# A change to a kernel

A Trainium2 kernel in raw Bass. Each change is traced through the code before it is run; then its result is given, and at the end why.

## The inputs

From the reference program:

~~~python
D_MODEL = 1024
BATCH = 1
SEQ = 1024
DEPTH = 1
MIX_WIDTH = D_MODEL // 2
HG_KEY_DIM = 128
HG_HEADS = MIX_WIDTH // HG_KEY_DIM
HG_VAL_DIM = MIX_WIDTH // HG_HEADS
HG_KEY_WIDTH = HG_HEADS * HG_KEY_DIM
HG_WIDTH = HG_HEADS * HG_VAL_DIM
HG_CHUNK = 64
DIFF_HEAD_DIM = 64
DIFF_HEADS = MIX_WIDTH // (2 * DIFF_HEAD_DIM)
DIFF_QK_WIDTH = DIFF_HEADS * 2 * DIFF_HEAD_DIM
DIFF_V_WIDTH = DIFF_HEADS * 2 * DIFF_HEAD_DIM
Q_BLOCK = 128
IN_WIDTH = 2 * HG_KEY_WIDTH + 2 * HG_WIDTH + 2 * DIFF_QK_WIDTH + 2 * DIFF_V_WIDTH + 2 * D_MODEL
RMS_EPS = 1e-6
kernel_name = "hybrid_hgrn2_diffattn_gated_block"
_drawn_inputs = setup_inputs
def setup_inputs(seed: int = 0) -> dict:
    key = jax.random.key(seed)
    ks = jax.random.split(key, 20)
    f32 = jnp.float32
    n = lambda k, shape, s: jax.random.normal(k, shape, f32) * s
    return {
        "x": n(ks[0], (BATCH, SEQ, D_MODEL), 1.0),
        "c": n(ks[1], (BATCH, D_MODEL), 1.0),
        "w_ada": n(ks[2], (DEPTH, D_MODEL, 3 * D_MODEL), D_MODEL ** -0.5),
        "b_ada": n(ks[3], (DEPTH, 3 * D_MODEL), 0.01),
        "g_pre": 1.0 + n(ks[4], (DEPTH, D_MODEL), 0.02),
        "g_post": 1.0 + n(ks[5], (DEPTH, D_MODEL), 0.02),
        "w_in": n(ks[6], (DEPTH, D_MODEL, IN_WIDTH), D_MODEL ** -0.5),
        "lb_logits": n(ks[7], (DEPTH + 1, HG_KEY_WIDTH), 0.5),
        "hg_norm_gain": 1.0 + n(ks[8], (DEPTH, HG_WIDTH), 0.02),
        "lambda_q1": n(ks[9], (DEPTH, DIFF_HEAD_DIM), 0.1),
        "lambda_k1": n(ks[10], (DEPTH, DIFF_HEAD_DIM), 0.1),
        "lambda_q2": n(ks[11], (DEPTH, DIFF_HEAD_DIM), 0.1),
        "lambda_k2": n(ks[12], (DEPTH, DIFF_HEAD_DIM), 0.1),
        "diff_norm_gain": 1.0 + n(ks[13], (DEPTH, DIFF_V_WIDTH), 0.02),
        "w_branch_a": n(ks[14], (DEPTH, HG_WIDTH, D_MODEL), HG_WIDTH ** -0.5),
        "w_branch_b": n(ks[15], (DEPTH, DIFF_V_WIDTH, D_MODEL), DIFF_V_WIDTH ** -0.5),
        "w_out": n(ks[16], (DEPTH, D_MODEL, D_MODEL), D_MODEL ** -0.5),
    }
def setup_inputs(seed=0):
    import zlib
    import numpy as np
    out = dict(_drawn_inputs(seed))
    spreads = {}
    factors = {'b_ada': 3.826,
     'g_pre': 3.243,
     'g_post': 13.595,
     'hg_norm_gain': 31.342,
     'lambda_q1': 27.691,
     'lambda_k1': 41.558,
     'lambda_k2': 37.352,
     'diff_norm_gain': 38.007,
     'lambda_q2': 8.0}
    for name, (base, spread) in spreads.items():
        noise = np.random.default_rng([zlib.crc32(name.encode()), seed]).standard_normal(out[name].shape)
        drawn = base * np.exp(spread * noise) if base else spread * noise
        out[name] = __import__('jax').numpy.asarray(drawn.astype(out[name].dtype))
    for name, factor in factors.items():
        out[name] = (out[name] * factor).astype(out[name].dtype)
    return out
~~~

## The kernel

This version passes the check below. Parts that the changes do not touch are left out, as marked.

~~~python
from contextlib import ExitStack
import numpy as np
import concourse.bass as bass
from concourse import mybir
ALU = mybir.AluOpType
ACT = mybir.ActivationFunctionType
AX_X = mybir.AxisListType.X
F32 = mybir.dt.float32
F32R = mybir.dt.float32r
I32 = mybir.dt.int32
P = 128
D = 1024
S = 1024
KT = D // P
NT = S // P
HALF = 512
HEADS = 4
MIX = 512
LEVELS = [1, 2, 4, 8, 16, 32, 64]
EPS = 1e-6
LAM_INIT = 0.8 - 0.6 * 1.0
NEG = -1e30
BIG = 2.0 ** 64
DOWN = 2.0 ** -8
UP = 2.0 ** 16
RS = 2.0 ** -12
OVER = P / (RS * 2.0 ** 128)
RS_HALF = 2.0 ** -6
SCRATCH = 1024
BASE = {"q": 0, "f": 512, "i": 1024, "hg": 1536, "dq": 2048, "dk": 2560, "dv": 3072, "dg": 3584,
        "ma": 4096, "mb": 5120}
PAIRS = [("f", "q"), ("i", "hg"), ("dv", "dq"), ("dk", "dg")]
GROUPS = 4 * (HEADS + 2)
PROD = 7
STEPS = GROUPS * PROD
ROUND = 4 * PROD
M1, M2, M6, M5, M7, M3, M4 = range(PROD)
COPIED = (M1, M6, M5, M4)
ADDED = (M2, M7, M3)
def tile_of(g, j):
    r, pair = divmod(g, 4)
    if r < HEADS:
        return PAIRS[pair][j], r
    return ("ma" if r == HEADS else "mb"), 2 * pair + j
def at_product(r, kind_pair, x):
    return PROD * (4 * r + kind_pair) + x
def use(n):
    return n - 6
def slot(v):
    return v % 4 if v < 8 else (v - 8) % 3
def ring_at(v):
    return v - 3 if v < 11 else v - 2
def high_on_act(g):
    return g >= 2
def act_highs(v):
    return v - use(2 * PROD)
def pool_highs(v):
    return v
def act_reads(n):
    return sum((m % PROD) in COPIED for m in range(n + 1))
def dve_reads(n):
    return sum((m % PROD) in ADDED for m in range(2 * PROD, n + 1))
SLOTS = 2 * STEPS
ROUND_SLOTS = 2 * ROUND
ROWS = [7, 6, 5, 4, 3, 2, 1, 0]
QK_AT = [2, 7, 12, 17, 22, 27, 32, 36]
EXP_AT = [4, 9, 14, 19, 24, 29, 34, 37]
COMB_AT = [6, 11, 16, 21, 26, 31, 35, 39]
TR_AT = [(8, 9), (13, 14), (18, 19), (23, 24), (28,), (33,), (37,), (41,)]
PV_AT = [11, 16, 21, 26, 30, 35, 39, 43]
DVT_AT = (0, 3)
SSB_AT = (34, 50)
CLIPB_AT, SQB_AT, OVERB_AT, ROOTB_AT, FINB_AT = (30, 45), (31, 46), (42, 51), (45, 53), (46, 54)
GATEB_AT, MULB_AT = (10, 13), (11, 14)
F_AT = (10, 13)
LEV_AT = [18, 23, 28, 32, 37, 41, 45, 48]
VT_AT, KT_AT, ST_AT, O_AT, SSA_AT = (21, 26), (50, 51), (53, 54), (56, 57), (61, 63)
CLIPA_AT, SQA_AT, OVERA_AT, ROOTA_AT, FINA_AT = (58, 59), (59, 60), (63, 70), (73, 73), (75, 76)
GATEA_AT, MULA_AT = (25, 28), (26, 29)
GATEA_0, MULA_0 = (30, 33), (31, 34)
SUM_HIGH_AT = {16: M6, 20: M5, 24: M7, 28: M4}
SUM_LOW_AT = {17: M6, 21: M5, 26: M7, 30: M4}
EVICT_AT = {19: (2, 0), 23: (2, 1), 27: (3, 0), 29: (3, 1)}
Y_LOW_POOL = [0, 2, 4]
PIECES = [(0, 2), (2, 4), (4, 8)]
def units(m):
    out = []
    for h in range(HEADS):
        s = m - ROUND_SLOTS * (h + 1)
        for name, at in (("dvt", DVT_AT), ("ssb", SSB_AT)):
            out += [(name, h, z) for z in range(2) if s == at[z]]
        for p, i in enumerate(ROWS):
            if s == PV_AT[p]:
                out.append(("pv", h, i))
            if s == QK_AT[p]:
                out.append(("qk", h, i))
            out += [("tr", h, 2 * i + half) for half, at in enumerate(TR_AT[p]) if s == at]
    for h in range(HEADS):
        s = m - ROUND_SLOTS * h
        if s in LEV_AT:
            out.append(("lev", h, LEV_AT.index(s)))
        for name, at in (("vt", VT_AT), ("kt", KT_AT), ("st", ST_AT), ("o", O_AT), ("ssa", SSA_AT)):
            out += [(name, h, z) for z in range(2) if s == at[z]]
    return out
def attention(m, at):
    return [(h, z) for h in range(HEADS) for z in range(len(at)) if m == ROUND_SLOTS * (h + 1) + at[z]]
def recurrence(m, at, first=None):
    return [(h, z) for h in range(HEADS) for z in range(len(at))
            if m == ROUND_SLOTS * h + (first if first and h == 0 else at)[z]]
ORDER = [u for m in range(SLOTS) for u in units(m)]
AT = {u: n for n, u in enumerate(ORDER)}
BANK_Y = {"ssa": "act", "pv": "act", "kt": "act", "o": "act", "lev": "dve", "st": "dve"}
BANK_X = {"tr": "act", "vt": "act", "dvt": "act", "ssb": "act"}
def row_no(h, i):
    return NT * h + NT - 1 - i
def before(u, names):
    return sum(x[0] in names for x in ORDER[:AT[u]])
def y_act(u):
    return before(u, [k for k, e in BANK_Y.items() if e == "act"])
def y_dve(u):
    return before(u, [k for k, e in BANK_Y.items() if e == "dve"])
def x_act(u):
    return before(u, list(BANK_X))
Y_ALL_ACT = sum(BANK_Y.get(u[0]) == "act" for u in ORDER)
Y_ALL_DVE = sum(BANK_Y.get(u[0]) == "dve" for u in ORDER)
X_ALL = sum(u[0] in BANK_X for u in ORDER)
def tr_count(rows):
    h, p = divmod(rows, NT)
    return 12 * h + p + min(p, 4)
def build(nc, x, c, w_ada, b_ada, g_pre, g_post, w_in, lb_logits, hg_norm_gain, lambda_q1, lambda_k1,
          lambda_q2, lambda_k2, diff_norm_gain, w_branch_a, w_branch_b, w_out, out):
    ctx = ExitStack()
    with ctx:
        BLOCK = 4096
        START = SCRATCH + 128
        def block_at(name, at, n=1, dt=F32, shape=None):
            return nc.alloc_sbuf_tensor_at(name, shape or [P, int(n * 1024)], dt, offset=START + int(at * BLOCK))
# ... lines 138 to 140 left out
        ADA_AT = [[8 + kk / 2 for kk in range(KT)], [12 + kk / 2 for kk in range(KT)],
                  [4 + kk for kk in range(KT)]]
        ada = [[block_at(f"ada{p}_{kk}", ADA_AT[p][kk], (b - a) / 4) for kk in range(KT)]
               for p, (a, b) in enumerate(PIECES)]
        acc = block_at("acc", 36, 2)
        sq_x = block_at("sq_x", 38)
        x_in = block_at("x_in", 20, 8)
# ... lines 148 to 179 left out
        Y_AT = [36, 38, 40, 41, 43, 37, 39, 42]
# ... lines 181 to 190 left out
        WO_RAW = [24, 25, 26, 27, 12, 13, 14, 15]
        WO_HI = [0, 1, 2, 3, 4, 5, 6, 7]
# ... lines 193 to 200 left out
        def small(name, n, dt=F32):
            t = nc.alloc_sbuf_tensor_at(name, [P, n], dt, offset=small_at[0])
            small_at[0] += 4 * ((n + 7) // 8 * 8)
            return t
        ident = small("ident", P)
        causal = small("causal", P)
        ones = small("ones", P)
# ... lines 208 to 210 left out
        def col(n):
            used[0] += n
            return cols[:, used[0] - n:used[0]]
        c_col, b_mod, b_gate = col(KT), col(2 * KT), col(KT)
        pre_col, post_col = col(KT), col(KT)
        gain_a, gain_b, lb_raw = col(HEADS), col(HEADS), col(2 * HEADS)
        VECS = used[0]
        vec_cols = cols[:, 0:VECS]
        c_sig, c_silu, gate_col = col(KT), col(KT), col(KT)
# ... lines 220 to 227 left out
        ss_o, r_o, t_o = col(NT), col(NT), col(1)
        assert used[0] <= 256
        o_dram = [nc.dram_tensor(f"o_kept{b}", [HEADS, P, S], F32).ap() for b in "ab"]
        pj = [ctx.enter_context(nc.psum_tensor(f"pj{n}", [P, HALF], F32)) for n in range(2)]
        sp = ctx.enter_context(nc.psum_tensor("sp", [P, 2, 1024], F32))
        bx = ctx.enter_context(nc.psum_tensor("bx", [P, HALF], F32))
        by = ctx.enter_context(nc.psum_tensor("by", [P, HALF], F32))
        def sem(name):
            return ctx.enter_context(nc.semaphore(name))
        s_small = sem("s_small")
        s_vect = sem("s_vect")
        s_vec = sem("s_vec")
        s_lam = sem("s_lam")
        s_xl = [sem(f"s_xl{n}") for n in range(NT)]
        s_ada = [[sem(f"s_ada{p}_{kk}") for kk in range(KT // 2)] for p in range(2)]
        s_const = sem("s_const")
        s_sigc = sem("s_sigc")
# ... lines 245 to 248 left out
        s_rsq = sem("s_rsq")
        s_xna, s_xnb = sem("s_xna"), sem("s_xnb")
        s_xtr = sem("s_xtr")
        s_xt = sem("s_xt")
        s_acc = sem("s_acc")
        s_modp = sem("s_modp")
        s_mod = sem("s_mod")
        s_lb = sem("s_lb")
        s_gain = sem("s_gain")
        s_dv = sem("s_dv")
        s_b, s_bh, s_bl = sem("s_b"), sem("s_bh"), sem("s_bl")
# ... lines 260 to 266 left out
        s_wlo = sem("s_wlo")
        s_first = sem("s_first")
        s_proj = sem("s_proj")
# ... lines 270 to 326 left out
        mod_bank = sp[:, 1, HALF:2 * HALF]
        br_banks = [by, bx, sp[:, 1, 0:HALF], sp[:, 1, HALF:2 * HALF]]
        first_banks = [[by[:, :], bx[:, :]], [pj[0][:, :], pj[1][:, :]],
                       [sp[:, 0, 0:HALF], sp[:, 0, HALF:2 * HALF]], [sp[:, 1, 0:HALF], mod_bank]]
        XT_BANKS = [0, 1, 2, 3, 4, 5, 6, 0, 4, 5, 6, 4, 5, 6, 4, 5]
        xt_bank = [[first_banks[j][th] for th in range(2) for j in range(4)][n] for n in XT_BANKS]
        def part(t, n):
            return t[:, n * HALF:(n + 1) * HALF]
        def home(g, j, half):
            name, n = tile_of(g, j)
            buf = {"f": f, "q": q, "i": stage, "hg": gate_a, "dq": dq, "dk": dk, "dv": stage, "dg": gate_b,
                   "ma": y[n % KT], "mb": sb[n % KT]}[name]
            return part(buf, half)
        def y_free(eng, e):
            eng.wait_ge(s_unit["o"], 2 * HEADS)
            if e == 4:
                eng.wait_ge(s_unit["dvt"], 2 * HEADS)
            elif e == 5:
                eng.wait_ge(s_unit["ssa"], 2 * HEADS)
            elif e in (3, 7):
                eng.wait_ge(s_oah, 2 * HEADS)
        @block.sync
        def _(sp_):
            def load_w(g):
                for m in range(4):
                    j, kh = divmod(m, 2)
                    name, n = tile_of(g, j)
                    base = BASE[name] + P * n
                    sp_.dma_start(w_raw[g % 2][m][:, :].rearrange("p (k n) -> p k n", k=4),
                                  w_in_v[:, 4 * kh:4 * kh + 4, base:base + P]).then_inc(s_wq[g % 2][m], 16)
            def load_wb(m):
                b, mm = divmod(m, KT)
                if m >= 2:
                    sp_.wait_ge(s_wblo, m - 1)
                src = (w_branch_a if b == 0 else w_branch_b)[0].rearrange("(k p) n -> p k n", p=P)
                sp_.dma_start(wb_raw[m % 2][:, :].rearrange("p (k n) -> p k n", k=HEADS),
                              src[:, :, mm * P:(mm + 1) * P]).then_inc(s_wb[m % 2], 16)
            def load_half(g, kh):
                for j in range(2):
                    name, n = tile_of(g, j)
                    base = BASE[name] + P * n
                    sp_.dma_start(w_raw[g][2 * j + kh][:, :].rearrange("p (k n) -> p k n", k=4),
                                  w_in_v[:, 4 * kh:4 * kh + 4, base:base + P]).then_inc(s_wq[g][2 * j + kh], 16)
            w_mod = w_ada[0, :, 0:2 * D].rearrange("k (z f) -> k z f", z=2)
            for half in range(2):
                for t in range(4 * half, 4 * half + 4):
                    sp_.dma_start(x_in[:, t * D:(t + 1) * D], x_v[t * P:(t + 1) * P, :]).then_inc(s_xl[t], 16)
                load_half(half, 0)
            for p, (a, b) in enumerate(PIECES):
                for kk in range(KT):
                    if p == 2 and kk == 0:
                        sp_.wait_ge(s_acc, KT)
                    sp_.dma_start(ada[p][kk][:, :].rearrange("p (z f) -> p z f", z=2),
                                  w_mod[kk * P:(kk + 1) * P, :, a * P:b * P]).then_inc(s_ada[p % 2][kk // 2], 16)
            for half in range(2):
                load_half(half, 1)
            for n, t in enumerate((lambda_q1, lambda_k1, lambda_q2, lambda_k2)):
                sp_.dma_start(lam_in[:, n, :], t.to_broadcast([P, 64])).then_inc(s_lam, 16)
            for g in range(2, GROUPS):
                sp_.wait_ge(s_wlo, 6 if g == 2 else use(PROD * (g - 1)))
                load_w(g)
                if g == 3:
                    sp_.wait_ge(s_bl, 16)
                    sp_.wait_ge(s_t4, 1)
                    sp_.wait_ge(s_t3, 1)
# ... lines 392 to 403 left out
            for b in range(2):
                sp_.wait_ge(s_kept[b], 16 * HEADS)
            sp_.wait_ge(s_wlo, use(PROD * (GROUPS - 1)))
            load_wb(0)
            load_wb(1)
            sp_.wait_ge(s_proj, use(STEPS - PROD + M1) + 1)
            for h in range(HEADS):
                sp_.dma_start(o_raw[0][h][:, :], o_dram[0][h]).then_inc(s_or[0], 16)
            sp_.wait_ge(s_proj, use(STEPS - PROD + M5) + 1)
            for h in range(HEADS):
                sp_.dma_start(o_raw[1][h][:, :], o_dram[1][h]).then_inc(s_or[1], 16)
# ... lines 415 to 438 left out
        N_IDENT = 10 + 1
        N_CONST = 10 + 2 + 6 + 6
        @block.gpsimd
        def _(pool):
            def select(view, pattern, base, mult, fill, op=ALU.is_ge):
                pool.affine_select(out=view, in_=view, compare_op=op, fill=fill, base=base,
                                   pattern=pattern, channel_multiplier=mult).then_inc(s_const, 1)
                done[0] += 1
# ... lines 447 to 459 left out
            def combine(dst, a, b, op):
                if sums[0]:
                    pool.wait_ge(s_wsum, sums[0])
                pool.tensor_tensor(dst[:, :], a[:, :], b[:, :], op).then_inc(s_wsum, 1)
                sums[0] += 1
                pool.wait_ge(s_wsum, sums[0])
            def ring_free(v):
                if v >= 4:
                    pool.wait_ge(s_proj, ring_at(v))
            def high(v, raw):
                pool.tensor_copy(w_hi[slot(v)][:, :], raw[:, :]).then_inc(s_whi, 1)
            def low(v, g, raw):
                if high_on_act(g):
                    pool.wait_ge(s_whj, act_highs(v) + 1)
                else:
                    pool.wait_ge(s_whi, pool_highs(v) + 1)
                pool.tensor_tensor(w_lo[slot(v)][:, :], raw[:, :], w_hi[slot(v)][:, :].bitcast(F32),
                                   ALU.subtract).then_inc(s_wlo, 1)
            def split(v, g, raw):
                if not high_on_act(g):
                    high(v, raw)
                low(v, g, raw)
            def first_sum(g):
                for e in (0, 2):
                    pool.wait_ge(s_wq[g % 2][e], 16 * (g // 2 + 1))
                combine(w_raw[g % 2][2], w_raw[g % 2][0], w_raw[g % 2][2], ALU.subtract)
# ... lines 486 to 523 left out
            def wb_low(m):
                z = m % 2
                if m < 2:
                    pool.wait_ge(s_kept[0], 16 * HEADS)
                pool.wait_ge(s_wbhi, m + 1)
                pool.tensor_tensor(wb_lo[z][:, :], wb_raw[z][:, :], wb_hi[z][:, :].bitcast(F32),
                                   ALU.subtract).then_inc(s_wblo, 1)
            def wo_low(kk):
                pool.wait_ge(s_wohi, kk + 1)
                pool.tensor_tensor(wo_lo[kk][:, :], wo_raw[kk][:, :], wo_hi[kk][:, :].bitcast(F32),
                                   ALU.subtract).then_inc(s_wolo, 1)
            def y_low(m):
                pool.wait_ge(s_yhi, m + 1)
                pool.tensor_tensor(y_lo[m][:, :], y[m][:, :], y_hi[m][:, :].bitcast(F32), ALU.subtract).then_inc(s_ylop, 1)
# ... lines 538 to 549 left out
        def _(pe):
            def unit(u):
# ... lines 552 to 640 left out
                last.then_inc(s_unit[name], 1)
            pe.wait_ge(s_const, N_IDENT)
            pe.wait_ge(s_small, 7 * 16)
            pe.transpose(mod_bank[:, 0:VECS], vec_rows[0:VECS, :], ident[0:VECS, 0:VECS]).then_inc(s_vect, 1)
            def x_block(n):
                half, kk = divmod(n, KT)
                if n == 0:
                    pe.wait_ge(s_xna, 4)
                elif n == KT:
                    pe.wait_ge(s_xnb, 4)
                if n == 7:
                    pe.wait_ge(s_xt, 1)
                elif n >= 8:
                    pe.wait_ge(s_xt, n - 3 if n < 11 else n - 2)
                for t in range(4):
                    last = pe.transpose(xt_bank[n][:, t * P:(t + 1) * P],
                                        x_in[:, (4 * half + t) * D + kk * P:(4 * half + t) * D + (kk + 1) * P], ident[:, :])
                last.then_inc(s_xtr, 1)
            def mod_columns(p):
                a, b = PIECES[p]
                pe.wait_ge(s_acc, KT * (p + 1))
                if p:
                    pe.wait_ge(s_mod, p)
                for z in range(2):
                    for e in range(a, b):
                        c0 = 2 * P * a + z * P * (b - a) + P * (e - a)
                        last = pe.matmul(mod_bank[:, KT * z + e:KT * z + e + 1], acc[:, c0:c0 + P], ones[:, 0:1],
                                         start=True, stop=True)
                last.then_inc(s_modp, 1)
            def first_product(j, kh, th, kk):
                ks = slice(kk * P, (kk + 1) * P)
                v = 4 * kh + j
                bank, wh, wl = first_banks[j][th], w_hi[slot(v)][:, ks], w_lo[slot(v)][:, ks]
                m = ((M1, M7), (M2, M3))[kh][th]
                first, last = kh == 0 and kk == 0, kh == 1 and kk == 3
                pe.matmul(bank, wh, part(b_hi[m], kk), start=first, stop=False, skip_group_check=True)
                pe.matmul(bank, wh, part(b_lo[m], kk), start=False, stop=False, skip_group_check=True)
                return pe.matmul(bank, wl, part(b_hi[m], kk), start=False, stop=last, skip_group_check=True)
            for n in range(KT):
                x_block(n)
            pe.wait_ge(s_const, N_CONST)
            pe.wait_ge(s_vec, 1)
            mod_columns(0)
            pe.wait_ge(s_xt, KT)
            for _ in range(2):
                pe.matmul(first_banks[3][0], ident[:, :], sc[:, 0:HALF], start=True, stop=True)
            for kk in range(4):
                pe.wait_ge(s_bl, kk + 1)
                for j in range(4):
                    if kk == 0:
                        pe.wait_ge(s_wlo, j + 1)
                    first_product(j, 0, 0, kk)
                if kk == 0:
                    mod_columns(1)
                elif kk < 3:
                    for n in range(4):
                        x_block(KT + 4 * (kk - 1) + n)
            mod_columns(2)
            pe.wait_ge(s_xt, 2 * KT)
            for j in range(4):
                if j == 3:
                    pe.wait_ge(s_mod, len(PIECES))
                for kk in range(4):
                    if j == 0:
                        pe.wait_ge(s_bl, 4 + kk + 1)
                    last = first_product(j, 0, 1, kk)
                last.then_inc(s_proj, 1)
            for j, th in ((0, 0), (1, 0), (0, 1), (1, 1)):
                pe.wait_ge(s_wlo, 5 + j)
                for kk in range(4):
                    if j == 0:
                        pe.wait_ge(s_bl, 8 + 4 * th + kk + 1)
                    last = first_product(j, 1, th, kk)
                last.then_inc(s_proj if th else s_first, 1)
            for n in range(16):
                if n < PROD * 2:
                    for u in units(2 * PROD + n):
                        unit(u)
                j, th, kk = 2 + n // 8, n // 4 % 2, n % 4
                if n % 8 == 0:
                    pe.wait_ge(s_wlo, 5 + j)
                last = first_product(j, 1, th, kk)
                if kk == 3:
                    last.then_inc(s_proj if th else s_first, 1)
            def product(n, half):
                g, m = divmod(n, PROD)
                v = use(n)
                if half == 0:
# ... lines 729 to 732 left out
                    else:
                        pe.wait_ge(s_pjd, dve_reads(n - 2))
                    pe.wait_ge(s_wlo, v + 1)
                    if g == 2 and m in (M6, M5, M7, M4):
                        pe.wait_ge(s_blo[m], 1)
# ... lines 738 to 816 left out
        def _(act):
# ... lines 818 to 822 left out
            def square(t):
                act.wait_ge(s_xl[t], 16)
                if t:
                    act.wait_ge(s_ssx, t)
                act.activation(sq_x[:, :], x_in[:, t * D:(t + 1) * D], ACT.Square,
                               accum_out=ss_x[:, t:t + 1]).then_inc(s_ssx, 1)
            def root(half):
                act.wait_ge(s_rx, half + 1)
                r = r_x[:, 4 * half:4 * half + 4]
                act.activation(r, r, ACT.Sqrt, scale=RS_HALF * RS_HALF).then_inc(s_rsq, 1)
            def scale_x(t):
                x_t = x_in[:, t * D:(t + 1) * D]
                act.activation(x_t, x_t, ACT.Copy, scale=r_x[:, t:t + 1]).then_inc(s_xnb, 1)
            def x_out(n):
                half, kk = divmod(n, KT)
                act.wait_ge(s_xtr, n + 1)
                act.activation(part(xq[kk // 4][half], kk % 4), xt_bank[n], ACT.Copy).then_inc(s_xt, 1)
            HI_OF = ((M1, M7), (M2, M3))
            def affine(e):
                kh, th, kk = e // 8, e // 4 % 2, e % 4
                t = part(xq[kh][th], kk)
                act.wait_ge(s_xt, KT * th + 4 * kh + kk + 1)
                act.activation(t, t, ACT.Identity, scale=mod_s[:, 4 * kh + kk:4 * kh + kk + 1],
                               bias=mod_b[:, 4 * kh + kk:4 * kh + kk + 1]).then_inc(s_b, 1)
            def block_high(e):
                kh, th, kk = e // 8, e // 4 % 2, e % 4
                act.wait_ge(s_b, e + 1)
                act.activation(part(b_hi[HI_OF[kh][th]], kk), part(xq[kh][th], kk), ACT.Copy).then_inc(s_bh, 1)
            def blocks(e0, e1):
                affine(e0)
                for e in range(e0 + 1, e1):
                    affine(e)
                    block_high(e - 1)
                block_high(e1 - 1)
            square(0)
            square(1)
            act.wait_ge(s_vec, 1)
            act.activation(c_sig, c_col, ACT.Sigmoid).then_inc(s_sigc, 1)
            act.wait_ge(s_lb, 1)
            act.activation(lb, lb_diff, ACT.Sigmoid).then_inc(s_sigc, 1)
            act.activation(one_less_lb, lb_diff, ACT.Sigmoid, scale=-1.0).then_inc(s_sigc, 1)
            square(2)
            square(3)
            root(0)
            for t in range(4, NT):
                square(t)
            root(1)
            act.wait_ge(s_rsq, 2)
            for n in range(4):
                x_out(n)
            scale_x(4)
            x_out(4)
            x_out(5)
            scale_x(5)
            x_out(6)
            x_out(7)
            act.wait_ge(s_mod, 1)
            blocks(0, 2)
            scale_x(6)
            scale_x(7)
            act.wait_ge(s_mod, 2)
            blocks(2, 4)
            for n in range(KT, KT + 4):
                x_out(n)
            blocks(4, 5)
            for n in range(KT + 4, 2 * KT):
                x_out(n)
            blocks(5, 8)
            act.wait_ge(s_mod, 3)
            blocks(8, 16)
            def first_out(j, th):
                if th:
                    act.wait_ge(s_proj, 5 + j)
                else:
                    act.wait_ge(s_first, j + 1)
                act.activation(part((f, q, stage, gate_a)[j], th), first_banks[j][th], ACT.Copy).then_inc(s_pja, 1)
            def sum_high(m, raw):
                act.activation(b_hi[m][:, :], raw[:, :], ACT.Copy).then_inc(s_bhi[m], 1)
            def event(n):
                g, m = divmod(n, PROD)
                r = g // 4
                if m not in COPIED:
                    return
                act.wait_ge(s_proj, use(n) + 1)
                bank = pj[n % 2]
                if m == M1:
# ... lines 909 to 939 left out
            def gate_sig(gate, half):
                if gates[0]:
                    act.wait_ge(s_gm, gates[0])
                act.activation(sig[:, :], part(gate, half), ACT.Sigmoid).then_inc(s_gs, 1)
                gates[0] += 1
# ... lines 945 to 964 left out
            def merge_gate(g, m, j, half):
                if m == M4:
                    act.wait_ge(s_pja, act_reads(PROD * g + m))
                else:
                    act.wait_ge(s_pjd, dve_reads(PROD * g + m))
                act.activation(home(g, j, half), home(g, j, half), ACT.Sigmoid).then_inc(s_ms, 1)
# ... lines 971 to 1038 left out
            def o_high(b):
                act.wait_ge(s_or[b], 16 * HEADS)
                act.wait_ge(s_proj, use(STEPS - PROD + (M2 if b == 0 else M7)) + 1)
                for h in range(HEADS):
                    act.activation(o_hi[b][:, h * S:(h + 1) * S], o_raw[b][h][:, :], ACT.Copy).then_inc(s_ohi[b], 1)
            def wb_high(m):
                z = m % 2
                act.wait_ge(s_wb[z], 16 * (m // 2 + 1))
                if m >= 2:
                    act.wait_ge(s_unit["br"], 2 * (m - 1))
                act.activation(wb_hi[z][:, :], wb_raw[z][:, :], ACT.Copy).then_inc(s_wbhi, 1)
# ... lines 1050 to 1126 left out
            def wo_high(kk):
                act.wait_ge(s_wo[kk], 16)
                if kk == 4:
                    act.wait_ge(s_unit["br"], 16)
                act.activation(wo_hi[kk][:, :], wo_raw[kk][:, :], ACT.Copy).then_inc(s_wohi, 1)
# ... lines 1132 to 1148 left out
            def root_o(t):
                act.wait_ge(s_ro, t + 1)
                act.activation(r_o[:, t:t + 1], r_o[:, t:t + 1], ACT.Sqrt, scale=RS_HALF * RS_HALF).then_inc(s_rsqo, 1)
            for t in range(NT - 1):
                act.wait_ge(s_y2, t + 1)
# ... lines 1154 to 1157 left out
            for n in range(2):
                act.wait_ge(s_y2, NT + n)
                act.wait_ge(s_y2s, NT - 1 + n)
                act.activation(sq_o[:, 0:HALF], sp[:, 1, n * HALF:(n + 1) * HALF], ACT.Square,
                               accum_out=(ss_o[:, NT - 1:NT], t_o)[n]).then_inc(s_y2s, 1)
            root_o(NT - 1)
        @block.vector
        def _(dve):
            seq = [0]
            def then(ins):
                seq[0] += 1
                ins.then_inc(s_dv, 1)
                dve.wait_ge(s_dv, seq[0])
            dve.wait_ge(s_vect, 1)
            dve.tensor_copy(vec_cols, mod_bank[:, 0:VECS]).then_inc(s_vec, 1)
            dve.wait_ge(s_vec, 1)
            dve.tensor_tensor(lb_diff, lb_raw[:, 0:HEADS], lb_raw[:, HEADS:2 * HEADS], ALU.subtract).then_inc(s_lb, 1)
            dve.wait_ge(s_sigc, 1)
            then(dve.tensor_tensor(c_silu, c_col, c_sig, ALU.mult))
            dve.tensor_scalar(gain_a, gain_a, RS_HALF, None, ALU.mult)
            dve.tensor_scalar(gain_b, gain_b, (1.0 - LAM_INIT) * RS_HALF, None, ALU.mult).then_inc(s_gain, 1)
            def norm(half):
                dve.wait_ge(s_ssx, 4 * half + 4)
                ts = slice(4 * half, 4 * half + 4)
                then(dve.tensor_scalar(ss_x[:, ts], ss_x[:, ts], RS / D, EPS * RS, ALU.mult, ALU.add))
                dve.reciprocal(r_x[:, ts], ss_x[:, ts]).then_inc(s_rx, 1)
            def scale_x(t):
                x_t = x_in[:, t * D:(t + 1) * D]
                dve.tensor_scalar(x_t, x_t, r_x[:, t:t + 1], None, ALU.mult).then_inc(s_xna, 1)
            def add_ada(p, kk):
                a, b = PIECES[p]
                part_acc = acc[:, 2 * P * a:2 * P * b]
                if kk % 2 == 0:
                    dve.wait_ge(s_ada[p % 2][kk // 2], 64 if p == 2 else 32)
                if kk == 0:
                    dve.tensor_scalar(part_acc, ada[p][kk][:, :], c_silu[:, 0:1], None, ALU.mult).then_inc(s_acc, 1)
                else:
                    dve.wait_ge(s_acc, KT * p + kk)
                    dve.scalar_tensor_tensor(out=part_acc, in0=ada[p][kk][:, :], scalar=c_silu[:, kk:kk + 1], in1=part_acc,
                                             op0=ALU.mult, op1=ALU.add).then_inc(s_acc, 1)
            def mod_piece(p):
                a, b = PIECES[p]
                dve.wait_ge(s_modp, p + 1)
                psum = mod_bank[:, 0:2 * KT].rearrange("p (z e) -> p z e", z=2)
                then(dve.tensor_tensor(mod_both[:, :, a:b], psum[:, :, a:b], b_both[:, :, a:b], ALU.add))
                dve.scalar_tensor_tensor(out=mod_s[:, a:b], in0=mod_1[:, a:b], scalar=1.0, in1=pre_col[:, a:b], op0=ALU.add,
                                         op1=ALU.mult).then_inc(s_mod, 1)
            LO_OF = ((M1, M7), (M2, M3))
            def block_low(e):
                kh, th, kk = e // 8, e // 4 % 2, e % 4
                m = LO_OF[kh][th]
                dve.wait_ge(s_bh, e + 1)
                dve.tensor_tensor(part(b_lo[m], kk), part(xq[kh][th], kk), part(b_hi[m], kk).bitcast(F32),
                                  ALU.subtract).then_inc(s_bl, 1)
            norm(0)
            dve.wait_ge(s_rsq, 1)
            for t in range(4):
                scale_x(t)
            norm(1)
            for kk in range(KT):
                add_ada(0, kk)
            add_ada(1, 0)
            add_ada(1, 1)
            mod_piece(0)
            add_ada(1, 2)
            add_ada(1, 3)
            block_low(0)
            add_ada(1, 4)
            add_ada(1, 5)
            block_low(1)
            add_ada(1, 6)
            add_ada(1, 7)
            add_ada(2, 0)
            mod_piece(1)
            add_ada(2, 1)
            block_low(2)
            add_ada(2, 2)
            block_low(3)
            add_ada(2, 3)
            add_ada(2, 4)
            add_ada(2, 5)
            block_low(4)
            add_ada(2, 6)
            add_ada(2, 7)
            mod_piece(2)
            for e in range(5, 8):
                block_low(e)
            for kk in range(4):
                dve.tensor_tensor(part(b_raw[M5], kk), part(xq[0][1], kk), part(xq[0][0], kk), ALU.subtract).then_inc(s_t1, 1)
                block_low(8 + kk)
# ... lines 1248 to 1253 left out
            dve.tensor_tensor(b_raw[M4][:, :], xq[1][0][:, :], b_raw[M6][:, :], ALU.subtract).then_inc(s_t4, 1)
            dve.wait_ge(s_proj, 4)
            dve.tensor_tensor(b_raw[M7][:, :], xq[1][1][:, :], xq[0][1][:, :], ALU.subtract).then_inc(s_t3, 1)
            def sum_low(m, raw):
                dve.wait_ge(s_bhi[m], 1)
                dve.tensor_tensor(b_lo[m][:, :], raw[:, :], b_hi[m][:, :].bitcast(F32), ALU.subtract).then_inc(s_blo[m], 1)
            dve.wait_ge(s_gain, 1)
            dve.wait_ge(s_sigc, 3)
            dve.wait_ge(s_const, N_CONST)
            def event(n):
                g, m = divmod(n, PROD)
# ... lines 1265 to 1300 left out
            def gate_mul(gate, half):
                gates[0] += 1
                dve.wait_ge(s_gs, gates[0])
                dve.tensor_tensor(part(gate, half), part(gate, half), sig[:, :], ALU.mult).then_inc(s_gm, 1)
            fs = {1: f[:, :], 2: f2[:, :], 4: f[:, 0:256], 8: f[:, 256:384], 16: f[:, 384:448], 32: f[:, 448:480],
                  64: f64_, 128: f128_}
            def update(g):
                pairs = fs[g].rearrange("p (b s) -> p b s", s=2)
                qv = q[:, :].rearrange("p (b s j) -> p b s j", s=2, j=g)[:, :, 1, :]
                kv = k[:, :].rearrange("p (b s j) -> p b s j", s=2, j=g)[:, :, 0, :]
                shape = [P, 512 // g, g]
                dve.tensor_tensor(qv, qv, pairs[:, :, 0:1].to_broadcast(shape), ALU.mult)
                dve.tensor_tensor(kv, kv, pairs[:, :, 1:2].to_broadcast(shape), ALU.mult).then_inc(s_upd, 1)
# ... lines 1314 to 1373 left out
            def clip_a(h, n):
                dve.wait_ge(s_ya, y_act(("o", h, n)) + 1)
                dve.tensor_scalar(part(k, n), part(oa, n), BIG, -BIG, ALU.min, ALU.max).then_inc(s_clipa, 1)
            def clip_b(h, e):
                dve.wait_ge(s_ya, y_act(("pv", h, 0 if e else 4)) + 1)
                if e == 0:
                    dve.wait_ge(s_gm, gates[0])
                if e == 0 and h:
                    dve.wait_ge(s_obh, 2 * h)
                dve.tensor_scalar((sig, p1)[e][:, 0:HALF], part(ob, 1 - e), BIG, -BIG, ALU.min, ALU.max).then_inc(s_clipb, 1)
            def over(buf, done):
                then(dve.reciprocal(buf, buf))
                dve.scalar_tensor_tensor(out=buf, in0=buf, scalar=OVER, in1=buf, op0=ALU.is_gt, op1=ALU.mult).then_inc(done, 1)
            def combine(h, i):
                w, pair = (i + 1) * P, 2 * (i % 2)
                dve.wait_ge(s_exp, 2 * row_no(h, i) + 2)
                then(dve.reciprocal(rden[:, 0:2], den[:, pair:pair + 2]))
                then(dve.tensor_scalar(p1[:, 0:w], p1[:, 0:w], rden[:, 1:2], neg_lam, ALU.mult, ALU.mult))
                dve.scalar_tensor_tensor(out=p0[i % 2][:, 0:w], in0=p0[i % 2][:, 0:w], scalar=rden[:, 0:1], in1=p1[:, 0:w],
                                         op0=ALU.mult, op1=ALU.add).then_inc(s_comb, 1)
            def finish(o, root, gain, gate, done):
                then(dve.tensor_tensor(o, o, root, ALU.mult))
                dve.scalar_tensor_tensor(out=o, in0=o, scalar=gain, in1=gate, op0=ALU.mult, op1=ALU.mult).then_inc(done, 1)
            def o_low(b):
                for h in range(HEADS):
                    dve.wait_ge(s_ohi[b], h + 1)
                    if h == 0:
                        dve.wait_ge(s_proj, use(STEPS - PROD + (M6 if b == 0 else M3)) + 1)
                    cut = slice(h * S, (h + 1) * S)
                    dve.tensor_tensor(o_lo[b][:, cut], o_raw[b][h][:, :], o_hi[b][:, cut].bitcast(F32),
                                      ALU.subtract).then_inc(s_olo[b], 1)
# ... lines 1405 to 1462 left out
            def y_low(m):
                dve.wait_ge(s_yhi, m + 1)
                dve.tensor_tensor(y_lo[m][:, :], y[m][:, :], y_hi[m][:, :].bitcast(F32),
                                  ALU.subtract).then_inc(s_ylo, 1)
# ... lines 1467 to 1485 left out
            def norm_o(t):
                if t == NT - 1:
                    dve.wait_ge(s_y2s, NT + 1)
                    then(dve.tensor_tensor(ss_o[:, t:t + 1], ss_o[:, t:t + 1], t_o, ALU.add))
                else:
                    dve.wait_ge(s_y2s, t + 1)
                then(dve.tensor_scalar(ss_o[:, t:t + 1], ss_o[:, t:t + 1], RS / D, EPS * RS, ALU.mult, ALU.add))
                dve.reciprocal(r_o[:, t:t + 1], ss_o[:, t:t + 1]).then_inc(s_ro, 1)
                dve.wait_ge(s_rsqo, t + 1)
# ... lines 1495 to 1514 left out
_INS = ["x", "c", "w_ada", "b_ada", "g_pre", "g_post", "w_in", "lb_logits", "hg_norm_gain", "lambda_q1", "lambda_k1",
        "lambda_q2", "lambda_k2", "diff_norm_gain", "w_branch_a", "w_branch_b", "w_out"]
def kernel(**inputs):
# ... lines 1518 to 1521 left out
    for name in _INS:
        a = np.ascontiguousarray(inputs[name])
        arrays[f"in_{name}"] = a
        args.append(nc.dram_tensor(f"in_{name}", a.shape, mybir.dt.from_np(a.dtype), kind="ExternalInput").ap())
    out = nc.dram_tensor("out_x", inputs["x"].shape, F32, kind="ExternalOutput").ap()
# ... lines 1527 to 1530 left out
~~~

## The check

Each version is built for the chip and then run in the instruction-level simulator with its race detector on. The run must end, and the outputs must be finite and agree with the reference within bounds. A version can fail by a data race, a semaphore race, a deadlock, NaN or inf, wrong values, a read of memory that it has not written, or a refusal by the build. The simulator fills memory that was never written with NaN and refuses most reads of bytes that still belong to an earlier tile.

## Change 1, to the kernel above

~~~diff
--- before.py
+++ after.py
@@ -83,6 +83,8 @@
 EVICT_AT = {19: (2, 0), 23: (2, 1), 27: (3, 0), 29: (3, 1)}
 Y_LOW_POOL = [0, 2, 4]
 PIECES = [(0, 2), (2, 4), (4, 8)]
+DIRECT = [[4, 5, 6, 7], [0, 1, 2, 3]]
+ADDS = [4, 8, 16]
 def units(m):
     out = []
     for h in range(HEADS):
@@ -328,7 +330,7 @@
         br_banks = [by, bx, sp[:, 1, 0:HALF], sp[:, 1, HALF:2 * HALF]]
         first_banks = [[by[:, :], bx[:, :]], [pj[0][:, :], pj[1][:, :]],
                        [sp[:, 0, 0:HALF], sp[:, 0, HALF:2 * HALF]], [sp[:, 1, 0:HALF], mod_bank]]
-        XT_BANKS = [0, 1, 2, 3, 4, 5, 6, 0, 4, 5, 6, 4, 5, 6, 4, 5]
+        XT_BANKS = [0, 1, 2, 3, 4, 5, 6, 0, 6, 4, 5, 6, 6, 6, 6, 6]
         xt_bank = [[first_banks[j][th] for th in range(2) for j in range(4)][n] for n in XT_BANKS]
         def part(t, n):
             return t[:, n * HALF:(n + 1) * HALF]
@@ -368,16 +370,22 @@
                     sp_.dma_start(w_raw[g][2 * j + kh][:, :].rearrange("p (k n) -> p k n", k=4),
                                   w_in_v[:, 4 * kh:4 * kh + 4, base:base + P]).then_inc(s_wq[g][2 * j + kh], 16)
             w_mod = w_ada[0, :, 0:2 * D].rearrange("k (z f) -> k z f", z=2)
-            for half in range(2):
+            def load_x(half):
                 for t in range(4 * half, 4 * half + 4):
                     sp_.dma_start(x_in[:, t * D:(t + 1) * D], x_v[t * P:(t + 1) * P, :]).then_inc(s_xl[t], 16)
-                load_half(half, 0)
-            for p, (a, b) in enumerate(PIECES):
+            def load_piece(p):
+                a, b = PIECES[p]
                 for kk in range(KT):
-                    if p == 2 and kk == 0:
-                        sp_.wait_ge(s_acc, KT)
                     sp_.dma_start(ada[p][kk][:, :].rearrange("p (z f) -> p z f", z=2),
                                   w_mod[kk * P:(kk + 1) * P, :, a * P:b * P]).then_inc(s_ada[p % 2][kk // 2], 16)
+            load_x(0)
+            load_half(0, 0)
+            load_piece(0)
+            load_half(1, 0)
+            load_piece(1)
+            load_x(1)
+            sp_.wait_ge(s_modp, 1)
+            load_piece(2)
             for half in range(2):
                 load_half(half, 1)
             for n, t in enumerate((lambda_q1, lambda_k1, lambda_q2, lambda_k2)):
@@ -644,28 +652,38 @@
             pe.transpose(mod_bank[:, 0:VECS], vec_rows[0:VECS, :], ident[0:VECS, 0:VECS]).then_inc(s_vect, 1)
             def x_block(n):
                 half, kk = divmod(n, KT)
-                if n == 0:
-                    pe.wait_ge(s_xna, 4)
-                elif n == KT:
-                    pe.wait_ge(s_xnb, 4)
+                if n == KT:
+                    pe.wait_ge(s_xna, 6)
+                    pe.wait_ge(s_xnb, 2)
                 if n == 7:
                     pe.wait_ge(s_xt, 1)
-                elif n >= 8:
-                    pe.wait_ge(s_xt, n - 3 if n < 11 else n - 2)
+                elif n == 11:
+                    pe.wait_ge(s_xt, 9)
+                elif n >= 12:
+                    pe.wait_ge(s_xt, n)
                 for t in range(4):
                     last = pe.transpose(xt_bank[n][:, t * P:(t + 1) * P],
                                         x_in[:, (4 * half + t) * D + kk * P:(4 * half + t) * D + (kk + 1) * P], ident[:, :])
                 last.then_inc(s_xtr, 1)
+            def mod_direct(p, kk):
+                a, b = PIECES[p]
+                pe.wait_ge(s_ada[p][kk // 2], 32)
+                for z in range(2):
+                    for e in range(a, b):
+                        c0 = z * P * (b - a) + P * (e - a)
+                        last = pe.matmul(mod_bank[:, KT * z + e:KT * z + e + 1], ada[p][kk][:, c0:c0 + P], c_silu[:, kk:kk + 1],
+                                         start=(p == 0 and kk == DIRECT[p][0] and z == 0 and e == a), stop=False, skip_group_check=True)
+                return last
             def mod_columns(p):
                 a, b = PIECES[p]
-                pe.wait_ge(s_acc, KT * (p + 1))
-                if p:
+                pe.wait_ge(s_acc, ADDS[p])
+                if p == 2:
                     pe.wait_ge(s_mod, p)
                 for z in range(2):
                     for e in range(a, b):
                         c0 = 2 * P * a + z * P * (b - a) + P * (e - a)
                         last = pe.matmul(mod_bank[:, KT * z + e:KT * z + e + 1], acc[:, c0:c0 + P], ones[:, 0:1],
-                                         start=True, stop=True)
+                                         start=(p == 2), stop=True, skip_group_check=True)
                 last.then_inc(s_modp, 1)
             def first_product(j, kh, th, kk):
                 ks = slice(kk * P, (kk + 1) * P)
@@ -676,14 +694,28 @@
                 pe.matmul(bank, wh, part(b_hi[m], kk), start=first, stop=False, skip_group_check=True)
                 pe.matmul(bank, wh, part(b_lo[m], kk), start=False, stop=False, skip_group_check=True)
                 return pe.matmul(bank, wl, part(b_hi[m], kk), start=False, stop=last, skip_group_check=True)
-            for n in range(KT):
-                x_block(n)
-            pe.wait_ge(s_const, N_CONST)
-            pe.wait_ge(s_vec, 1)
-            mod_columns(0)
-            pe.wait_ge(s_xt, KT)
             for _ in range(2):
                 pe.matmul(first_banks[3][0], ident[:, :], sc[:, 0:HALF], start=True, stop=True)
+            for t in range(4):
+                if t == 3:
+                    pe.wait_ge(s_xnb, 1)
+                else:
+                    pe.wait_ge(s_xna, t + 1)
+                for n in range(KT - 1):
+                    last = pe.transpose(xt_bank[n][:, t * P:(t + 1) * P], x_in[:, t * D + n * P:t * D + (n + 1) * P], ident[:, :])
+                    if t == 3:
+                        last.then_inc(s_xtr, 1)
+                if t == 1:
+                    pe.wait_ge(s_gain, 1)
+                if t >= 1:
+                    mod_direct(0, DIRECT[0][t - 1])
+            mod_direct(0, DIRECT[0][3])
+            mod_columns(0)
+            x_block(KT - 1)
+            pe.wait_ge(s_const, N_CONST)
+            for kk in DIRECT[1]:
+                mod_direct(1, kk)
+            pe.wait_ge(s_xt, KT)
             for kk in range(4):
                 pe.wait_ge(s_bl, kk + 1)
                 for j in range(4):
@@ -692,26 +724,34 @@
                     first_product(j, 0, 0, kk)
                 if kk == 0:
                     mod_columns(1)
-                elif kk < 3:
-                    for n in range(4):
-                        x_block(KT + 4 * (kk - 1) + n)
-            mod_columns(2)
+            for n in range(4):
+                x_block(KT + n)
+            pe.wait_ge(s_xt, KT + 3)
+            for kk in range(4):
+                pe.wait_ge(s_bl, 4 + kk + 1)
+                for j in range(2):
+                    last = first_product(j, 0, 1, kk)
+                    if kk == 3:
+                        last.then_inc(s_proj, 1)
+                x_block(KT + 4 + kk)
+                if kk == 1:
+                    mod_columns(2)
             pe.wait_ge(s_xt, 2 * KT)
-            for j in range(4):
+            for j in range(2, 4):
                 if j == 3:
                     pe.wait_ge(s_mod, len(PIECES))
                 for kk in range(4):
-                    if j == 0:
-                        pe.wait_ge(s_bl, 4 + kk + 1)
                     last = first_product(j, 0, 1, kk)
                 last.then_inc(s_proj, 1)
-            for j, th in ((0, 0), (1, 0), (0, 1), (1, 1)):
-                pe.wait_ge(s_wlo, 5 + j)
+            for th in range(2):
                 for kk in range(4):
-                    if j == 0:
-                        pe.wait_ge(s_bl, 8 + 4 * th + kk + 1)
-                    last = first_product(j, 1, th, kk)
-                last.then_inc(s_proj if th else s_first, 1)
+                    pe.wait_ge(s_bl, 8 + 4 * th + kk + 1)
+                    for j in range(2):
+                        if kk == 0 and th == 0:
+                            pe.wait_ge(s_wlo, 5 + j)
+                        last = first_product(j, 1, th, kk)
+                        if kk == 3:
+                            last.then_inc(s_proj if th else s_first, 1)
             for n in range(16):
                 if n < PROD * 2:
                     for u in units(2 * PROD + n):
@@ -854,40 +894,45 @@
                     affine(e)
                     block_high(e - 1)
                 block_high(e1 - 1)
-            square(0)
-            square(1)
+            act.wait_ge(s_const, 3)
+            act.activation(t_o, ones[:, 0:1], ACT.Sqrt)
+            for t in range(4):
+                square(t)
+            root(0)
             act.wait_ge(s_vec, 1)
             act.activation(c_sig, c_col, ACT.Sigmoid).then_inc(s_sigc, 1)
             act.wait_ge(s_lb, 1)
             act.activation(lb, lb_diff, ACT.Sigmoid).then_inc(s_sigc, 1)
             act.activation(one_less_lb, lb_diff, ACT.Sigmoid, scale=-1.0).then_inc(s_sigc, 1)
-            square(2)
-            square(3)
-            root(0)
-            for t in range(4, NT):
+            act.wait_ge(s_rsq, 1)
+            scale_x(3)
+            act.activation(t_o, ones[:, 0:1], ACT.Sqrt)
+            for n in range(KT):
+                x_out(n)
+            act.wait_ge(s_mod, 1)
+            blocks(0, 1)
+            blocks(1, 2)
+            square(4)
+            square(5)
+            act.wait_ge(s_mod, 2)
+            blocks(2, 4)
+            for t in range(6, NT):
                 square(t)
             root(1)
             act.wait_ge(s_rsq, 2)
-            for n in range(4):
+            scale_x(7)
+            x_out(KT)
+            blocks(4, 5)
+            for n in range(KT + 1, KT + 3):
                 x_out(n)
-            scale_x(4)
-            x_out(4)
-            x_out(5)
-            scale_x(5)
-            x_out(6)
-            x_out(7)
-            act.wait_ge(s_mod, 1)
-            blocks(0, 2)
-            scale_x(6)
-            scale_x(7)
-            act.wait_ge(s_mod, 2)
-            blocks(2, 4)
-            for n in range(KT, KT + 4):
-                x_out(n)
-            blocks(4, 5)
-            for n in range(KT + 4, 2 * KT):
-                x_out(n)
-            blocks(5, 8)
+            blocks(5, 6)
+            x_out(KT + 3)
+            x_out(KT + 4)
+            blocks(6, 7)
+            x_out(KT + 5)
+            blocks(7, 8)
+            x_out(KT + 6)
+            x_out(KT + 7)
             act.wait_ge(s_mod, 3)
             blocks(8, 16)
             def first_out(j, th):
@@ -1172,10 +1217,6 @@
             dve.tensor_copy(vec_cols, mod_bank[:, 0:VECS]).then_inc(s_vec, 1)
             dve.wait_ge(s_vec, 1)
             dve.tensor_tensor(lb_diff, lb_raw[:, 0:HEADS], lb_raw[:, HEADS:2 * HEADS], ALU.subtract).then_inc(s_lb, 1)
-            dve.wait_ge(s_sigc, 1)
-            then(dve.tensor_tensor(c_silu, c_col, c_sig, ALU.mult))
-            dve.tensor_scalar(gain_a, gain_a, RS_HALF, None, ALU.mult)
-            dve.tensor_scalar(gain_b, gain_b, (1.0 - LAM_INIT) * RS_HALF, None, ALU.mult).then_inc(s_gain, 1)
             def norm(half):
                 dve.wait_ge(s_ssx, 4 * half + 4)
                 ts = slice(4 * half, 4 * half + 4)
@@ -1189,10 +1230,10 @@
                 part_acc = acc[:, 2 * P * a:2 * P * b]
                 if kk % 2 == 0:
                     dve.wait_ge(s_ada[p % 2][kk // 2], 64 if p == 2 else 32)
-                if kk == 0:
-                    dve.tensor_scalar(part_acc, ada[p][kk][:, :], c_silu[:, 0:1], None, ALU.mult).then_inc(s_acc, 1)
+                if kk == (0, KT // 2, 0)[p]:
+                    dve.tensor_scalar(part_acc, ada[p][kk][:, :], c_silu[:, kk:kk + 1], None, ALU.mult).then_inc(s_acc, 1)
                 else:
-                    dve.wait_ge(s_acc, KT * p + kk)
+                    dve.wait_ge(s_acc, ADDS[p] - (KT // 2, KT, KT)[p] + kk)
                     dve.scalar_tensor_tensor(out=part_acc, in0=ada[p][kk][:, :], scalar=c_silu[:, kk:kk + 1], in1=part_acc,
                                              op0=ALU.mult, op1=ALU.add).then_inc(s_acc, 1)
             def mod_piece(p):
@@ -1211,37 +1252,42 @@
                                   ALU.subtract).then_inc(s_bl, 1)
             norm(0)
             dve.wait_ge(s_rsq, 1)
-            for t in range(4):
-                scale_x(t)
-            norm(1)
-            for kk in range(KT):
+            scale_x(0)
+            scale_x(1)
+            dve.wait_ge(s_sigc, 1)
+            then(dve.tensor_tensor(c_silu, c_col, c_sig, ALU.mult))
+            dve.tensor_scalar(gain_a, gain_a, RS_HALF, None, ALU.mult)
+            dve.tensor_scalar(gain_b, gain_b, (1.0 - LAM_INIT) * RS_HALF, None, ALU.mult).then_inc(s_gain, 1)
+            scale_x(2)
+            for kk in range(4):
                 add_ada(0, kk)
-            add_ada(1, 0)
-            add_ada(1, 1)
             mod_piece(0)
-            add_ada(1, 2)
-            add_ada(1, 3)
+            add_ada(1, 4)
             block_low(0)
-            add_ada(1, 4)
             add_ada(1, 5)
             block_low(1)
             add_ada(1, 6)
             add_ada(1, 7)
+            mod_piece(1)
+            block_low(2)
+            block_low(3)
             add_ada(2, 0)
-            mod_piece(1)
             add_ada(2, 1)
-            block_low(2)
-            add_ada(2, 2)
-            block_low(3)
-            add_ada(2, 3)
+            norm(1)
+            dve.wait_ge(s_rsq, 2)
+            for t in range(4, 7):
+                scale_x(t)
+            for kk in range(2, 4):
+                add_ada(2, kk)
+            block_low(4)
             add_ada(2, 4)
             add_ada(2, 5)
-            block_low(4)
+            block_low(5)
             add_ada(2, 6)
             add_ada(2, 7)
+            block_low(6)
+            block_low(7)
             mod_piece(2)
-            for e in range(5, 8):
-                block_low(e)
             for kk in range(4):
                 dve.tensor_tensor(part(b_raw[M5], kk), part(xq[0][1], kk), part(xq[0][0], kk), ALU.subtract).then_inc(s_t1, 1)
                 block_low(8 + kk)
~~~

### Trace

1. The hunks, in order.
- `DIRECT`, `ADDS`: which w_ada blocks PE multiplies itself, and the `s_acc` totals.
- `XT_BANKS`: banks of transposes 8 to 15.
- sync: x and piece loads reordered; piece 2 now waits `s_modp`.
- PE `x_block`, `mod_direct`, `mod_columns`: waits on `s_xna`, `s_xnb`, `s_xt`, `s_ada`; accumulation in `mod_bank`.
- PE body: warm-up on `sc` moved, per-tile transposes, interleaved first products.
- ACT: dummy Sqrt into `t_o`, squares and `x_out` reordered, `scale_x` only for 3 and 7.
- DVE: `c_silu` and gains moved; adds 4, 4, 8; `scale_x` for 0 to 2 and 4 to 6.

2. Add counts. Piece 0 adds kk 0..3, giving `s_acc` 1..4. Piece 1 adds kk 4..7, giving 5..8, and its wait is 8-8+kk: kk=5 waits 5, kk=7 waits 7. Piece 2 waits 8+kk: kk=1 waits 9, kk=7 waits 15. The totals 4, 8, 16 equal `ADDS`. The initial kk of `(0, KT // 2, 0)[p]` agrees with the calls.

3. Piece buffers. `ada[0]` occupies blocks 8 to 12 and `ada[2]` blocks 4 to 12, so piece 2 overwrites piece 0. Could PE still be reading `ada[0][4..7]`? `sp_.wait_ge(s_modp, 1)` follows `mod_columns(0)`, which comes after every `mod_direct(0, ..)`; the Trainium skill page on TensorE says matmuls complete in program order. DVE's reads are covered by PE's `s_acc` 4. The same wait keeps piece 2 from feeding the 32-waits on `s_ada[0]`; DVE then waits for 64.

4. `c_silu` as moving operand: written under `then`, before `s_gain`. PE waits `s_gain` 1 at t=1 and calls `mod_direct(0,4)` afterwards. This also covers the removed `s_vec` wait, because DVE waited `s_vec` before it.

5. has_written. The only start is p=0, kk=4, z=0, e=0. It clears the whole `mod_bank`, including bits left by the vector transpose. Columns 0,1,8,9, and later 2,3,10,11, overwrite first and then accumulate. `mod_columns(0)` and `(1)` add with start=False. `mod_columns(2)` starts each column anew; earlier columns were already read, since it waits `s_mod` 2. The values are right.

6. Transposes. Banks by index: 0 by, 1 pj0, 2 sp00, 3 sp10, 4 bx, 5 pj1, 6 sp01, 7 `mod_bank`. n=0..6 use 0..6, and n=7 uses 0 after `s_xt` 1. Before n=8 PE holds `s_xt` 8. n=8,9,10 use 6,4,5; n=11 uses 6 after `s_xt` 9, the copy of block 8. n=12..15 use 6 and wait `s_xt` n. Products of j=0,1 into 4 and 5 wait `s_xt` 11. j=2 into 6 waits 16; j=3 into 7 waits `s_mod` 3. Scaled tiles: xna reaches 3 then 6, xnb 1 then 2. These waits hold.

7. Deadlock? ACT's first `x_out(7)` needs xtr 8, given by `x_block(7)` on `s_xt` 1. `s_mod` 1 needs `s_modp` 1, with no ACT input. `block_low(0)` needs `blocks(0, 1)`; PE kk=0 then gives `s_modp` 2, `s_mod` 2 and `blocks(2, 4)`. `norm(1)` needs eight squares, queued before `root(1)`. `x_out(12)` needs xtr 13, hence `s_bl` 5, from `blocks(4, 5)` already past. `x_out(13)` needs `s_bl` 6, from `blocks(5, 6)`. `x_out(14)` needs `s_bl` 7, from `blocks(6, 7)`, and `x_out(15)` needs `s_bl` 8, from `blocks(7, 8)`. `mod_columns(2)` needs 16 adds, which lie behind `block_low(5)` only. There is no cycle in the printed lines.

8. kh=0, th=1 gives `s_proj` 1..4 in j order; kh=1 gives, for j=0,1, `s_first` 1,2 and `s_proj` 5,6. `ring_at(4)` is 1, so slot 0 is released after its last use. This agrees with `first_out`.

9. `t_o` is written twice by ACT's dummy Sqrt. Between the writes lie waits on `s_ssx` 1..3, increments of instructions behind the first write on a FIFO engine. The reader comes at the end. `s_const` 3 must cover the memset of `ones`; that line is left out. Likewise `sc` is now read after `s_const` 11 instead of 24, and its writer is left out. `xq` and `b_hi` are now written before the last squares write `sq_x`; their addresses are left out. None of these is decided here.

10. `mod_bank` between engines. The old `mod_columns(1)` began with `if p: pe.wait_ge(s_mod, p)`. Now only p=2 waits. For `mod_columns(1)` itself, PE has waited `s_bl` 1, and `block_low(0)` stands behind `mod_piece(0)` on DVE: ordered. But `mod_direct(1, kk)` writes the same bank earlier. The PE stream is `mod_columns(0)`, incrementing `s_modp`; `x_block(7)`, waiting `s_xt` 1; `s_const` 24; then `mod_direct(1, 0)`, waiting only `s_ada[1][0]` 32. DVE, released by that `s_modp`, runs `mod_piece(0)`, reading `psum[:, :, 0:2]`, i.e. columns 0,1,8,9 of `mod_bank`, and reports on `s_mod`.

11. Does any of those waits imply the read is over? `s_xt` 1 comes from `x_out(0)`, which ACT issues before `act.wait_ge(s_mod, 1)`. `s_const` is the pool's and `s_ada[1]` is DMA's. PE's `s_xt` 8 follows the writes and also precedes ACT's `s_mod` wait. So nothing orders the DVE read against PE writes to columns 2,3,10,11. The bytes are disjoint, but all 128 partitions of one 2 KiB bank are touched. The Trainium skill page on PSUM says a TensorE write and a VectorE read of one bank and quadrant collide even at disjoint columns, and must be guarded by bank.

12. Timing usually separates the two, since four transposes stand between. Order by semaphores does not. That is the fault met first; the unseen `sc`, `ones` and `sq_x` questions rank below it. The arithmetic, counts and progress all appear sound, so the remaining route to a pass is a detector that compares only exact bytes. The forecast is a PSUM bank race between `mod_direct(1, ..)` and `mod_piece(0)`.

Verdict before the run: it fails with a data race (chance of passing: 40 in 100).

### Result

The version failed with a data race.

~~~text
PsumBankConflict: PSUM bank conflict (core 0): DVE READ(sp) and the earlier PE WRITE(sp) both use PSUM bank 5, partitions 0-31, and nothing orders them: the earlier instruction is PE instruction #62 and engine DVE is only synchronized with PE instructions through #51.
Prior Instruction I-1647 :  PE Matmult out=[dt.float32@sp_set+1546:[[2048, 128], [1, 1]]] in=[dt.float32@cols_234_set+73:[[256, 128], [1, 1]], dt.float32@ada1_1_79_set+256:[[512, 128], [1, 128]]] start_tensor_calc=False stop_tensor_calc=False tile_size=(128, 128) tile_position=(0, 0) 
Current Instruction I-8492 : DVE TensorTensor wait:S[s_modp]>=1 out=[dt.float32@cols_234_set+88:[[256, 128], [8, 2], [1, 2]]] in=[dt.float32@sp_set+1536:[[2048, 128], [8, 2], [1, 2]], dt.float32@cols_234_set+8:[[256, 128], [8, 2], [1, 2]]] op=AluOpType.add  update:S[s_dv]++1
~~~

## Trying a fix

Steps 10 and 11 found it: the PE write I-1647, column 10 from `ada1_1`, is `mod_direct(1, 1)`; the DVE read I-8492 is `mod_piece(0)`, both in bank 5. PE needs `s_mod` 1 before its first piece-1 matmul; `mod_columns(1)` is too late.

~~~diff
--- before.py
+++ after.py
@@ -714,4 +714,5 @@
             x_block(KT - 1)
             pe.wait_ge(s_const, N_CONST)
+            pe.wait_ge(s_mod, 1)
             for kk in DIRECT[1]:
                 mod_direct(1, kk)
~~~

`s_mod` 1 comes after the read of `mod_bank`, and `mod_piece(0)` needs only `s_modp` 1, `s_acc` 4 and DVE's earlier work, so no cycle arises. `x_block(7)` stays before the wait, so ACT's copies proceed. The later read by `mod_piece(1)` is already guarded before `mod_columns(2)`. The left-out addresses of `xq` and `b_hi` against `sq_x` and the piece buffers remain the main risk of a second fault; a pass is the likelier result. Chance of passing: 80 in 100.

The patched version passed the check.

The run confirms that the race is gone and that the wait closes no cycle in the simulator; the patched version was not run on a chip. It cures the fault. It gives up the overlap of piece 1's `mod_direct` matmuls with `mod_piece(0)`. The PE work queued behind them already waited `s_bl` 1, and `block_low(0)` stands behind `mod_piece(0)` on DVE.

## Why change 1 failed

The PSUM page of the Trainium skill decides the case: a TensorE write and a VectorE read of one bank and quadrant must not overlap, even at disjoint columns. Before the change `if p: pe.wait_ge(s_mod, p)` stood ahead of every piece-1 write to the bank. On a chip an overlap would raise an error and could corrupt the read, so harm is possible whenever the timings meet (not run).

The trace in hindsight. The forecast was right. Steps 10 and 11 decided it.

Step 7 has two false phrases. "with no ACT input": before `mod_columns(0)` PE waits `s_xnb` 1, given by ACT's `scale_x(3)`, and `c_silu` needs ACT's `s_sigc`; both are issued before ACT's `s_mod` wait, so no cycle follows. "behind `block_low(5)` only": the 16 adds also lie behind `block_low(0)` to `block_low(4)`, two `mod_piece` calls, `norm(1)` and the `scale_x` calls for 4 to 6.

Step 9 rested on left-out lines and left `sc`, `ones` and `sq_x` open; the patched version keeps those accesses and passes, which settles them for the simulator. Step 12's "Timing usually separates the two" was a guess; its detector doubt is settled, since the check compares banks.

To carry over. When PE writes are moved ahead of a wait that once stood before every write to a PSUM bank, check that another wait still orders them after any pending ScalarE or VectorE access to the same bank and quadrant, even where the columns are disjoint.
